# A change to a kernel

A Trainium2 kernel in Tile. Each change is traced through the code before it is run; then its result is given, and at the end why.

## The inputs

From the reference program:

~~~python
D_MODEL = 1024
BATCH = 1
SEQ = 512
DEPTH = 1
D_CONV = D_MODEL // 2
CONV_WIDTH = 31
M_INNER = D_MODEL // 2
M_HEADS = 4
M_HEAD_DIM = M_INNER // M_HEADS
QK_CONV_WIDTH = 4
CHUNK = 64
N_GROUPS = 4
E_PER_GROUP = 8
N_EXPERTS = N_GROUPS * E_PER_GROUP
TOP_K = 2
D_EXPERT = D_MODEL // 2
EXPERT_ROWS = 128
RMS_EPS = 1e-6
LN_EPS = 1e-5
IN_WIDTHS = (D_CONV, D_CONV, M_INNER, M_INNER, M_INNER, M_INNER, M_HEADS, M_HEADS, D_MODEL, D_MODEL)
D_IN = 2 * D_CONV + 4 * M_INNER + 2 * M_HEADS + 2 * D_MODEL
DEPTH_2 = 2
N_A_LAYERS = DEPTH_2 // 2
N_B_LAYERS = DEPTH_2 - N_A_LAYERS
A_HEADS = 8
A_DK = 128
A_DV = 128
A_CONV = 4
A_CHUNK = 64
A_QK = A_HEADS * A_DK
A_V = A_HEADS * A_DV
A_IN = 2 * A_QK + 2 * A_V + 2 * A_HEADS
B_HEADS = 16
B_KV_HEADS = 4
B_GROUP = B_HEADS // B_KV_HEADS
B_DH = 64
B_WINDOW = 128
B_BLOCK = 128
FFN_DIM = 2816
FFN_CONV = 3
EPS = 1e-6
_drawn_inputs = setup_inputs
def setup_inputs(seed=0):
    out = dict(first_inputs(seed))
    for name, value in second_inputs(seed + 1).items():
        if name != "x":
            out[name + "_2"] = value
    return out
def setup_inputs(seed=0):
    import zlib
    import numpy as np
    out = dict(_drawn_inputs(seed))
    spreads = {}
    factors = {'g_norm1': 6.671,
     'conv_dw_b': 5.256,
     'conv_ln_g': 8.0,
     'conv_ln_b': 6.669,
     'qk_conv_b': 7.338,
     'm_norm_g': 8.0,
     'g_norm2': 3.239,
     'b_rg': 8.0,
     'b_re': 8.0,
     'kv_norm_2': 3.631,
     'kv_b_2': 3.668,
     'b_norm_2': 6.147,
     'b_b_q_2': 8.0,
     'b_b_o_2': 9.834,
     'f_conv_b_2': 2.992,
     'b_sinks_2': 7.7}
    for name, (base, spread) in spreads.items():
        noise = np.random.default_rng([zlib.crc32(name.encode()), seed]).standard_normal(out[name].shape)
        drawn = base * np.exp(spread * noise) if base else spread * noise
        out[name] = __import__('jax').numpy.asarray(drawn.astype(out[name].dtype))
    for name, factor in factors.items():
        out[name] = (out[name] * factor).astype(out[name].dtype)
    return out
~~~

## The kernel

This version passes the check below. Parts that the changes do not touch are left out, as marked.

~~~python
from contextlib import ExitStack
import numpy as np
import concourse.bass as bass
import concourse.tile as tile
from concourse import mybir
from concourse.masks import make_identity
F32 = mybir.dt.float32
F32R = mybir.dt.float32r
I32 = mybir.dt.int32
U8 = mybir.dt.uint8
ACTF = mybir.ActivationFunctionType
ALU = mybir.AluOpType
AX = mybir.AxisListType
PSUM = bass.MemoryType.PSUM
DRAM = bass.MemoryType.DRAM
T = 512
NT = 4
D = 1024
KD = 8
EPS = 1e-6
class Net:
    def __init__(self, ctx, tc, a):
        self.ctx, self.tc, self.nc, self.a = ctx, tc, tc.nc, a
        self.pools = {}
        self.n = 0
    def pool(self, name, bufs=1, space=None, ctx=None):
        kw = {} if space is None else {"space": space}
        p = (ctx or self.ctx).enter_context(self.tc.tile_pool(name=name, bufs=bufs, **kw))
        self.pools[name] = p
        return p
    def tl(self, pool, tag, shape, dt=F32, bufs=None):
        self.n += 1
        kw = {} if bufs is None else {"bufs": bufs}
        return self.pools[pool].tile(shape, dt, tag=tag, name=f"{tag}_{self.n}", **kw)
    def act(self, dt=F32, shape=(128, T)):
        return self.tl("act", "act", list(shape), dt)
    def small(self, shape, dt=F32, tag="small"):
        n = 1
        for x in shape[1:]:
            n *= x
        if n >= 64:
            return self.act(dt, shape)
        return self.tl("small", f"{tag}{shape[1:]}{dt}", list(shape), dt)
    def const(self, name, shape, dt=F32):
        return self.pools["cst"].tile(list(shape), dt, name=name, tag=name)
# ... lines 46 to 63 left out
    def res(self):
        return self.tl("res", "res", [128, T])
    def mm_ps(self):
        return self.tl("ps", "mm", [128, T], F32, bufs=3)
    def wk_ps(self):
        return self.tl("ps", "wk", [128, T], F32, bufs=self.n_wk)
    def raw(self, src, n):
        t = self.tl("raw", "raw", [128, 2048])
        self.nc.sync.dma_start(out=t[:, :n], in_=src)
        return t
    def split_w(self, src, n):
        hi = self.tl("w", "whi", [128, 1024], F32R)
        lo = self.tl("w", "wlo", [128, 1024], F32R)
        self.split(hi[:, :n], lo[:, :n], src)
        return hi, lo
    def split(self, hi, lo, src):
        self.nc.scalar.copy(out=hi, in_=src)
        self.nc.vector.tensor_tensor(out=lo, in0=src, in1=hi.bitcast(F32), op=ALU.subtract)
    def split_act(self, src, scale=None):
        hi, lo = self.act(F32R), self.act(F32R)
        if scale is None:
            self.split(hi, lo, src)
        else:
            self.nc.scalar.activation(out=hi, in_=src, func=ACTF.Copy, scale=scale)
            self.nc.vector.scalar_tensor_tensor(
                out=lo, in0=src, scalar=scale, in1=hi.bitcast(F32), op0=ALU.mult, op1=ALU.subtract)
        return hi, lo
    def dense(self, p, w, x, first=True, last=True, off=0):
        for _ in self.dense_steps(p, w, x, first, last, off):
            pass
    def dense_steps(self, p, w, x, first=True, last=True, off=0):
        wh, wl = w
        n = len(x)
        mm = self.nc.tensor.matmul
        for k, (xh, xl) in enumerate(x):
            s = slice(off + k * 128, off + (k + 1) * 128)
            mm(out=p, lhsT=wh[:, s], rhs=xh, start=first and k == 0, stop=False)
            yield
            mm(out=p, lhsT=wh[:, s], rhs=xl, start=False, stop=False)
            yield
            mm(out=p, lhsT=wl[:, s], rhs=xh, start=False, stop=last and k == n - 1)
            yield
    def rsqrt_cols(self, x, n, scale, eps):
        y = self.small([128, n], tag="rsqrt")
        for _ in self.rsqrt_steps(y, x, n, scale, eps):
            pass
        return y
    def rsqrt_steps(self, out, x, n, scale, eps):
        nc = self.nc
        v, i, y, h = self.small([128, n]), self.small([128, n], I32), self.small([128, n]), self.small([128, n])
        nc.vector.tensor_scalar(out=v, in0=x, scalar1=scale, scalar2=eps, op0=ALU.mult, op1=ALU.add)
        yield
        nc.vector.tensor_scalar(out=i, in0=v.bitcast(I32), scalar1=1, scalar2=None, op0=ALU.logical_shift_right)
# ... lines 117 to 131 left out
    def colsums(self, p, src, first=True, last=True, c0=0):
        for i in range(NT):
            self.nc.tensor.matmul(out=p[:, c0 + i:c0 + i + 1], lhsT=src[:, i * 128:(i + 1) * 128], rhs=self.ones,
                                  start=first and i == 0, stop=last and i == NT - 1)
    def sumsq(self, p, hs, gain=None, c0=0, first=True, last=True, direct=False):
        nc = self.nc
        acc = None
        for k, h in enumerate(hs):
            sq = self.act()
            nc.scalar.activation(out=sq, in_=h, func=ACTF.Square, scale=1.0 if gain is None else gain[:, k:k + 1])
            if direct:
                self.colsums(p, sq, first and k == 0, last and k == len(hs) - 1, c0)
# ... lines 144 to 150 left out
    def bcast_cols(self, r):
        p = self.wk_ps()
        for i in range(NT):
            self.nc.tensor.matmul(out=p[:, i * 128:(i + 1) * 128], lhsT=r[:, i:i + 1].to_broadcast([128, 128]),
                                  rhs=self.ident, start=True, stop=True)
        return p
    def bcast_sb(self, r):
        pb = self.bcast_cols(r)
        rb = self.act()
        self.nc.scalar.copy(out=rb, in_=pb)
        return rb
    def rms(self, hs, eps=EPS, direct=False):
        p = self.wk_ps()
        self.sumsq(p, hs, direct=direct)
        r = self.rsqrt_cols(p[:, :NT], NT, 1.0 / D, eps)
        return r, self.bcast_sb(r)
    def narrow(self, src, n, x):
# ... lines 168 to 183 left out
        return o
    def conv(self, z, taps, bias=None):
        nc = self.nc
        n = len(taps)
        y = self.act()
        if bias is None:
            nc.scalar.activation(out=y, in_=z, func=ACTF.Copy, scale=taps[n - 1])
        else:
            nc.scalar.activation(out=y, in_=z, func=ACTF.Identity, scale=taps[n - 1], bias=bias)
        for j in range(n - 1):
            s = n - 1 - j
# ... lines 195 to 197 left out
    def ffn(self, hs, gain, w_up, taps, bias, w_down):
# ... lines 199 to 201 left out
        NP = 22
        for half in range(2):
            av = []
            for i in range(half * 11, half * 11 + 11):
                w = self.raw(w_up(i), 2048)
                ys = []
                for j in range(2):
# ... lines 209 to 213 left out
                    c = j * NP + i
                    ys.append(self.conv(z, [taps[:, t, c:c + 1] for t in range(3)], bias[:, c:c + 1]))
                g = self.act()
                nc.scalar.activation(out=g, in_=ys[0], func=ACTF.Silu)
# ... lines 218 to 221 left out
            for m in range(KD):
                w = self.raw(w_down(half, m), 1408)
                p = self.mm_ps()
                for k0, k1 in ((0, 6), (6, 11)):
                    wp = self.split_w(w[:, k0 * 128:k1 * 128], (k1 - k0) * 128)
                    self.dense(p, wp, av[k0:k1], first=k0 == 0, last=k1 == 11)
                h = self.res()
                nc.vector.tensor_tensor(out=h, in0=p, in1=hs[m], op=ALU.add)
# ... lines 230 to 246 left out
class Delta:
# ... lines 248 to 263 left out
    def rows(self, name, p, n):
        nc = self.nc
        t = self.pools["act"].tile([40, T], F32R, tag=name, name=name, bufs=1)
        nc.gpsimd.memset(t.bitcast(F32), 0.0)
        nc.scalar.copy(out=t[0:n], in_=p[0:n])
        nc.vector.tensor_tensor(out=t[32:32 + n], in0=p[0:n], in1=t[0:n].bitcast(F32), op=ALU.subtract)
        return t
    def row_bcast(self, p, rows, h):
        self.nc.tensor.matmul(out=p, lhsT=self.pick[:, h:h + 1].to_broadcast([40, 128]), rhs=rows, start=True, stop=True)
    def delta(self, x2, gf, x, sums, w_gate16, w_head, taps, dtB, alogB, onorm, w_out):
# ... lines 274 to 286 left out
        G = {}
        for n in ("beta", "nbeta", "gc", "gl", "egc", "ek", "egl"):
            G[n] = self.const("dl_" + n, [128, NT, 8])
        th = self.small([128, NT, 8])
        nc.scalar.activation(out=th, in_=ba[:, :, 0:8], func=ACTF.Tanh, scale=0.5)
        nc.vector.tensor_scalar(out=G["beta"], in0=th, scalar1=0.5, scalar2=0.5, op0=ALU.mult, op1=ALU.add)
        nc.vector.tensor_scalar(out=G["nbeta"], in0=G["beta"], scalar1=-1.0, scalar2=None, op0=ALU.mult)
        ea = self.small([128, 8])
        self.tc.keep_in_program_order(nc.scalar.activation(out=ea, in_=alogB, func=ACTF.Exp))
        xa = self.small([128, NT, 8])
        nc.vector.tensor_tensor(out=xa, in0=ba[:, :, 8:16], in1=dtB.unsqueeze(1).to_broadcast([128, NT, 8]), op=ALU.add)
# ... lines 298 to 313 left out
        nc.vector.tensor_tensor(out=d, in0=G["gl"], in1=G["gc"], op=ALU.subtract)
        nc.scalar.activation(out=G["egc"], in_=G["gc"], func=ACTF.Exp)
        nc.scalar.activation(out=G["egl"], in_=G["gl"], func=ACTF.Exp)
        nc.scalar.activation(out=G["ek"], in_=d, func=ACTF.Exp)
        self.G = G
        for _ in qkv(0):
            pass
        rb1 = self.bcast_sb(r1)
        on = []
# ... lines 323 to 331 left out
        def finish():
            k, p, wp = todo.pop(0)
            self.dense(p, wp, on[7:], first=False, off=7 * 128)
            t, h = self.act(), self.res()
            nc.vector.scalar_tensor_tensor(out=t, in0=x2[k], scalar=gf[:, k:k + 1], in1=rb1, op0=ALU.mult, op1=ALU.mult)
            nc.vector.tensor_tensor(out=h, in0=p, in1=t, op=ALU.add)
            new.append(h)
# ... lines 339 to 354 left out
    def softplus(self, x, shape):
# ... lines 356 to 358 left out
        nc.scalar.activation(out=a, in_=x, func=ACTF.Abs)
        nc.scalar.activation(out=e, in_=a, func=ACTF.Exp, scale=-1.0)
        nc.vector.tensor_scalar(out=d, in0=e, scalar1=2.0, scalar2=None, op0=ALU.add)
        q = n()
# ... lines 363 to 381 left out
    def dl_tile(self, w):
        nc = self.nc
        wp = self.split_w(w, 1024)
        p = self.mm_ps()
        self.dense(p, wp, self.dl_x)
        z = self.act()
        nc.vector.tensor_tensor(out=z, in0=p, in1=self.dl_rb, op=ALU.mult)
        return z
# ... lines 390 to 406 left out
    def dl_gates(self, w_head, ot, on):
        nc = self.nc
        for h in range(8):
# ... lines 410 to 417 left out
            for n in range(NT):
                c = slice(n * 128, n * 128 + 128)
                nc.tensor.transpose(out=pt[:, c], in_=ot[h][:, c], identity=self.ident)
            o = self.act()
# ... lines 422 to 424 left out
    def dl_pre(self, s, h):
        nc, G = self.nc, self.G
        mm = nc.tensor.matmul
        b3 = lambda t: t.rearrange("p (n c) -> p n c", n=NT)
        col = lambda n: G[n][:, :, h]
        bl = lambda t, n: t[:, n * 128:n * 128 + 128]
        p = self.wk_ps()
# ... lines 432 to 442 left out
        fe, fd = self.small([128, NT]), self.small([128, NT])
        nc.vector.scalar_tensor_tensor(out=fe, in0=rk, scalar=-1.0, in1=col("egc"), op0=ALU.mult, op1=ALU.mult)
        nc.vector.tensor_tensor(out=fd, in0=rk, in1=col("ek"), op=ALU.mult)
        pk = self.wk_ps()
        for n in range(NT):
# ... lines 448 to 461 left out
        for n in range(NT):
            nc.vector.tensor_scalar(out=bl(dt, n), in0=bl(pb, n), scalar1=G["gc"][:, n, h:h + 1], scalar2=0.0,
                                    op0=ALU.subtract, op1=ALU.min)
        nc.scalar.activation(out=dt, in_=dt, func=ACTF.Exp)
        DT = self.act()
        nc.gpsimd.affine_select(out=b3(DT), in_=b3(dt), pattern=[[0, NT], [1, 128]], compare_op=ALU.is_ge, fill=0.0,
                                base=0, channel_multiplier=-1)
        eg = self.act()
        nc.scalar.activation(out=eg, in_=pb, func=ACTF.Exp)
        qd = self.act()
        nc.vector.tensor_tensor(out=qd, in0=s["q"], in1=eg, op=ALU.mult)
# ... lines 473 to 506 left out
        def put(t, l, j, p):
            m = self.masks[:, 2 * l + j].rearrange("p (g c) -> p g c", c=1 << l)
            nc.vector.copy_predicated(out=half(t, l, j), mask=m.unsqueeze(1).to_broadcast([128, NT, 64 >> l, 1 << l]),
                                      data=p)
# ... lines 511 to 544 left out
    def dl_scan(self, s, h, ot):
# ... lines 546 to 548 left out
        bl = lambda t, n: t[:, n * 128:n * 128 + 128]
        po = self.tl("ps", "po", [128, T], F32, bufs=1)
        S = None
        for n in range(NT):
# ... lines 553 to 558 left out
            if n:
                mm(out=bl(po, n), lhsT=bl(s["qd"], n), rhs=S, start=True, stop=False)
            mm(out=bl(po, n), lhsT=bl(s["aT"], n), rhs=vn, start=n == 0, stop=True)
            if n < NT - 1:
                pS = pv[:, 128:256]
# ... lines 564 to 568 left out
                else:
                    nc.vector.tensor_copy(out=S2, in_=pS)
                S = S2
            yield
        ss = self.small([128, NT])
        for n in range(NT):
            j = self.tl("small", "s128", [128, 128], F32, bufs=6)
            nc.scalar.activation(out=j, in_=bl(po, n), func=ACTF.Square, accum_out=ss[:, n:n + 1])
        t, t2 = self.small([128, NT]), self.small([128, NT])
        nc.vector.tensor_tensor(out=t, in0=ss, in1=s["rq"], op=ALU.mult)
        nc.vector.tensor_tensor(out=t2, in0=t, in1=s["rq"], op=ALU.mult)
        ro = self.rsqrt_cols(t2, NT, 1.0 / 128, EPS)
        f = self.small([128, NT])
        nc.vector.tensor_tensor(out=f, in0=ro, in1=s["rq"], op=ALU.mult)
        o = self.act()
        nc.vector.tensor_tensor(out=b3(o), in0=b3(po), in1=f.unsqueeze(2).to_broadcast([128, NT, 128]), op=ALU.mult)
        ot[h] = o
        yield
NB = 16
FILL = 12 * [(4, 4, 4)] + 3 * [(4, 4, 3)] + 4 * [(2, 2, 2)]
class Attn:
    def attn_consts(self):
        nc = self.nc
        d = self.const("distM", [128, 256])
        nc.gpsimd.iota(d, pattern=[[-1, 256]], base=128, channel_multiplier=1,
                       allow_small_or_imprecise_dtypes=True)
        nc.gpsimd.affine_select(out=d, in_=d, pattern=[[-1, 256]], compare_op=ALU.is_ge, fill=1e30,
                                base=128, channel_multiplier=1)
        nc.gpsimd.affine_select(out=d, in_=d, pattern=[[1, 256]], compare_op=ALU.is_ge, fill=1e30,
                                base=-1, channel_multiplier=-1)
        self.distM = d
        self.qscale = self.const("qscale", [128, KD])
        self.nslope = self.const("nslope", [128, 16])
        for h in range(16):
            slope = 2.0 ** (-(h + 1) / 2)
            nc.gpsimd.memset(self.nslope[:, h:h + 1], -slope)
            o = 64 * (h % 2)
            nc.gpsimd.memset(self.qscale[o:o + 64, h // 2:h // 2 + 1], 0.125 / slope)
    def attn(self, hs, g_kv, g_q, w_k, b_k, w_v, bvB, w_q, b_q, sinkB, w_o, b_o):
        nc = self.nc
        mm = nc.tensor.matmul
        x = [self.split_act(hs[k], g_kv[:, k:k + 1]) for k in range(KD)]
        r, rb = self.rms(hs)
        bq = self.small([128, KD])
        nc.vector.tensor_tensor(out=bq, in0=b_q, in1=self.qscale, op=ALU.mult)
        nsink = self.small([128, 16])
        nc.vector.tensor_scalar(out=nsink, in0=sinkB, scalar1=-1.0, scalar2=None, op0=ALU.mult)
        kk = [None] * 4
        w = self.raw(w_k, 2048)
        for j in range(2):
            wp = self.split_w(w[:, j * 1024:(j + 1) * 1024], 1024)
            p = self.mm_ps()
            self.dense(p, wp, x)
            z = self.act()
            nc.vector.tensor_tensor(out=z, in0=p, in1=rb, op=ALU.mult)
            for e in range(2):
                t = kk[2 * j + e] = self.act()
                for o in range(2):
                    nc.scalar.activation(out=t[64 * o:64 * o + 64], in_=z[64 * e:64 * e + 64], func=ACTF.Identity,
                                         bias=b_k[64 * e:64 * e + 64, j:j + 1])
        xq = [self.split_act(hs[k], g_q[:, k:k + 1]) for k in range(KD)]
        w = self.raw(w_v, 2048)
        wv = [self.split_w(w[:, j * 1024:(j + 1) * 1024], 1024) for j in range(2)]
        vt = []
        for i in range(NT):
            p = self.mm_ps()
            for k in range(KD):
                xh, xl = x[k]
                wh, wl = wv[k // 4]
                ws = slice((k % 4) * 256, (k % 4) * 256 + 256)
                ts = slice(i * 128, i * 128 + 128)
                mm(out=p[:, :256], lhsT=xh[:, ts], rhs=wh[:, ws], start=k == 0, stop=False)
                mm(out=p[:, :256], lhsT=xh[:, ts], rhs=wl[:, ws], start=False, stop=False)
                mm(out=p[:, :256], lhsT=xl[:, ts], rhs=wh[:, ws], start=False, stop=k == KD - 1)
            if i % 2 == 0:
                v2 = self.act()
            v = v2[:, (i % 2) * 256:(i % 2) * 256 + 256]
            nc.vector.scalar_tensor_tensor(out=v, in0=p[:, :256], scalar=r[:, i:i + 1], in1=bvB,
                                           op0=ALU.mult, op1=ALU.add)
            vt.append(v)
        qs, oT, new, held, raws = {}, [], [], {}, {}
        def weights(src, m):
            if m % 2 == 0:
                raws[0] = self.raw(src(m // 2), 2048)
            return self.split_w(raws[0][:, (m % 2) * 1024:(m % 2) * 1024 + 1024], 1024)
        def prep(kind, m):
            if kind < 2:
                return weights(w_q if kind == 0 else w_o, m)
        def turn(kind, m, wp):
            if kind == 0:
                p = self.mm_ps()
                yield from self.dense_steps(p, wp, xq)
                z = self.act()
                nc.vector.tensor_tensor(out=z, in0=p, in1=rb, op=ALU.mult)
                q = self.act()
                nc.scalar.activation(out=q, in_=z, func=ACTF.Identity, scale=self.qscale[:, m:m + 1],
                                     bias=bq[:, m:m + 1])
                qs[m] = q
            elif kind == 1:
                held[m] = self.mm_ps(), wp
                yield from self.dense_steps(held[m][0], wp, oT[:4], last=False)
            else:
                yield from self.dense_steps(*held[m], oT[4:6], first=False, last=False, off=512)
        def turns(units):
            w = prep(*units[0])
            for u, nxt in zip(units, units[1:] + [None]):
                w2 = prep(*nxt) if nxt else None
                yield from turn(*u, w)
                w = w2
        def fill(n):
            for _ in range(n):
                next(work, None)
        work = turns([(0, m) for m in range(KD)] + [(1, m) for m in range(3)] + [(2, m) for m in range(3)])
        with self.tc.manual_schedule(engines={mybir.EngineType.PE}):
            fill(49)
            st = {}
            for i in range(NB + 3):
                if i < NB:
                    g, n = divmod(i, NT)
                    if n == 0:
                        oT += [(self.act(F32R), self.act(F32R)) for _ in range(2)]
                    st[i] = dict(g=g, n=n)
                    self.attn_scores(st[i], [qs[2 * g], qs[2 * g + 1]], kk[g], nsink, sinkB)
                fill(FILL[i][0])
                if 0 <= i - 1 < NB:
                    self.attn_turn(st[i - 1])
                fill(FILL[i][1])
                if 0 <= i - 2 < NB:
                    self.attn_values(st[i - 2], vt)
                fill(FILL[i][2])
                if 0 <= i - 3:
                    self.attn_out(st.pop(i - 3), oT)
            for _ in work:
                pass
        for m in range(KD):
            if m in held:
                p, wp = held[m]
                self.dense(p, wp, oT[6:], first=False, off=768)
            else:
                wp = weights(w_o, m)
                p = self.mm_ps()
                self.dense(p, wp, oT)
            h = self.res()
            nc.vector.scalar_tensor_tensor(out=h, in0=p, scalar=b_o[:, m:m + 1], in1=hs[m], op0=ALU.add, op1=ALU.add)
            new.append(h)
        return new
    def attn_scores(self, s, qs, kk, nsink, sinkB):
        nc = self.nc
        g, n = s["g"], s["n"]
        nk = 256 if n else 128
        k0 = (n - 1) * 128 if n else 0
        dm = self.distM[:, 256 - nk:]
        qt = slice(n * 128, n * 128 + 128)
        mx = self.small([128, 4])
        ss = s["s"] = []
        for j in range(2):
            p = self.wk_ps()
            t = self.act()
            for o in range(2):
                h = 2 * j + o
                c = slice(o * 256, o * 256 + nk)
                r = slice(64 * o, 64 * o + 64)
                nc.tensor.matmul(out=p[:, c], lhsT=qs[j][r, qt], rhs=kk[r, k0:k0 + nk], start=True, stop=True)
                nc.vector.tensor_tensor_reduce(out=t[:, c], in0=p[:, c], in1=dm, scale=1.0, scalar=-3e38,
                                               op0=ALU.subtract, op1=ALU.max, accum_out=mx[:, h:h + 1])
            ss.append(t)
        hsl = slice(4 * g, 4 * g + 4)
        nm = self.small([128, 4])
        nc.vector.tensor_tensor(out=mx, in0=mx, in1=self.nslope[:, hsl], op=ALU.mult)
        nc.vector.tensor_tensor(out=nm, in0=mx, in1=nsink[:, hsl], op=ALU.min)
        es = self.small([128, 4])
        nc.vector.tensor_tensor(out=es, in0=nm, in1=sinkB[:, hsl], op=ALU.add)
        den = self.small([128, 4])
        for j in range(2):
            for o in range(2):
                c = slice(o * 256, o * 256 + nk)
                hh = 2 * j + o
                nc.scalar.activation(out=ss[j][:, c], in_=ss[j][:, c], func=ACTF.Exp,
                                     scale=2.0 ** (-(4 * g + hh + 1) / 2), bias=nm[:, hh:hh + 1], accum_out=den[:, hh:hh + 1])
        nc.scalar.activation(out=es, in_=es, func=ACTF.Exp)
        nc.vector.tensor_tensor(out=den, in0=den, in1=es, op=ALU.add)
        s["rd"] = self.small([128, 4])
        nc.vector.reciprocal(out=s["rd"], in_=den)
    def attn_turn(self, s):
        nc = self.nc
        nb = 2 if s["n"] else 1
        pts = s["p"] = []
        for j in range(2):
            pt = self.wk_ps()
            t = self.act()
            for o in range(2):
                for b in range(nb):
                    c = slice(o * 256 + b * 128, o * 256 + b * 128 + 128)
                    nc.tensor.transpose(out=pt[:, c], in_=s["s"][j][:, c], identity=self.ident)
            v = lambda x: x if nb == 2 else x.rearrange("p (o k) -> p o k", o=2)[:, :, :128]
            if j == 0:
                nc.vector.tensor_copy(out=v(t), in_=v(pt))
            else:
                nc.scalar.copy(out=v(t), in_=v(pt))
            pts.append(t)
    def attn_values(self, s, vt):
        nc = self.nc
        g, n = s["g"], s["n"]
        nb = 2 if n else 1
        po = self.wk_ps()
        for hh in range(4):
            for b in range(nb):
                c = slice((hh % 2) * 256 + b * 128, (hh % 2) * 256 + b * 128 + 128)
                nc.tensor.matmul(out=po[:, hh * 64:hh * 64 + 64], lhsT=s["p"][hh // 2][:, c],
                                 rhs=vt[n - nb + 1 + b][:, g * 64:g * 64 + 64], start=b == 0, stop=b == nb - 1)
        s["o"] = self.act()
        nc.vector.tensor_tensor(out=s["o"][:, :256].rearrange("p (h d) -> p h d", h=4),
                                in0=po[:, :256].rearrange("p (h d) -> p h d", h=4),
                                in1=s["rd"].unsqueeze(2).to_broadcast([128, 4, 64]), op=ALU.mult)
    def attn_out(self, s, oT):
        n = s["n"]
        qt = slice(n * 128, n * 128 + 128)
        pq = self.wk_ps()
        for j in range(2):
            self.nc.tensor.transpose(out=pq[:, j * 128:j * 128 + 128], in_=s["o"][:, j * 128:j * 128 + 128],
                                     identity=self.ident)
        for j in range(2):
            hi, lo = oT[2 * s["g"] + j]
            self.split(hi[:, qt], lo[:, qt], pq[:, j * 128:j * 128 + 128])
def chain(*gens):
    for g in gens:
        yield from g
class Mixer:
    def ada_step(self, acc, w, cs, k):
        nc = self.nc
        if k == 0:
            nc.vector.tensor_scalar(out=acc, in0=w, scalar1=cs[:, k:k + 1], scalar2=None, op0=ALU.mult)
        else:
            nc.vector.scalar_tensor_tensor(out=acc, in0=w, scalar=cs[:, k:k + 1], in1=acc, op0=ALU.mult, op1=ALU.add)
    def ada_sum(self, accs):
        p = self.wk_ps()
        for j, t in enumerate(accs):
            self.nc.tensor.matmul(out=p[:, j:j + 1], lhsT=t, rhs=self.ones, start=True, stop=True)
        return p
    def ada_put(self, mod, p, b_ada, c, n):
        self.nc.vector.tensor_tensor(out=mod[:, c:c + n], in0=p[:, :n], in1=b_ada[:, c:c + n], op=ALU.add)
    def ada_part(self, w_ada, parts, cs, b_ada, mod):
        for i in parts:
            acc = self.tl("ada", "acc", [128, 1024], F32, 1)
            for k in range(KD):
                w = self.tl("ada", "ada", [128, 1024])
                self.nc.sync.dma_start(out=w, in_=w_ada(i, k // 2)[:, (k % 2) * 1024:(k % 2) * 1024 + 1024])
                self.ada_step(acc, w, cs, k)
                yield
            p = self.ada_sum([acc[:, j * 128:j * 128 + 128] for j in range(8)])
            self.ada_put(mod, p, b_ada, i * 8, 8)
            yield
    def ada_first(self, w_ada, cs, b_ada, mod, g_norm1, g1, xs, ts):
        nc = self.nc
        p = self.wk_ps()
        self.sumsq(p, xs, direct=True)
        r = self.small([128, NT], tag="r")
        norm = self.rsqrt_steps(r, p[:, :NT], NT, 1.0 / D, EPS)
        acc = self.tl("ada", "acc", [128, 1024], F32, 1)
        for k in range(KD):
            if k % 2 == 0:
                w = self.raw(w_ada(1, k // 2), 2048)
            self.ada_step(acc, w[:, (k % 2) * 1024:(k % 2) * 1024 + 1024], cs, k)
            if k > 1:
                next(norm, None)
                next(norm, None)
        for _ in norm:
            pass
        rb = self.bcast_sb(r)
        p1 = self.ada_sum([acc[:, j * 128:j * 128 + 128] for j in range(8)])
        p0 = self.wk_ps()
        for q in range(2):
            w = self.raw(w_ada(0, q), 2048)
            for k in range(4 * q, 4 * q + 4):
                for j in range(4):
                    c = (k % 4) * T + j * 128
                    nc.tensor.matmul(out=p0[:, j:j + 1], lhsT=w[:, c:c + 128], rhs=cs[:, k:k + 1],
                                     start=k == 0 and j == 0, stop=k == KD - 1 and j == 3)
        acc = self.act()
        for k in range(KD):
            t = self.act()
            nc.vector.tensor_tensor(out=t, in0=xs[k], in1=rb, op=ALU.mult)
            ts.append(t)
            if k == 2:
                self.ada_put(mod, p1, b_ada, 8, 8)
                nc.vector.scalar_tensor_tensor(out=g1, in0=mod[:, 8:16], scalar=1.0, in1=g_norm1,
                                               op0=ALU.add, op1=ALU.mult)
            if k % 4 == 0:
                w = self.raw(w_ada(0, 2 + k // 4), 2048)
            self.ada_step(acc, w[:, (k % 4) * T:(k % 4 + 1) * T], cs, k)
        p2 = self.ada_sum([acc[:, j * 128:j * 128 + 128] for j in range(4)])
        self.ada_put(mod, p0, b_ada, 0, 4)
        self.ada_put(mod, p2, b_ada, 4, 4)
    def halved(self, name, t):
        o = self.const(name, t.shape)
        self.nc.vector.tensor_scalar(out=o, in0=t, scalar1=0.5, scalar2=None, op0=ALU.mult)
        return o
    def glu_conv(self, wab, x, taps, bias, us):
        nc = self.nc
        for i in range(4):
            w = self.raw(wab(i), 2048)
            zs = []
            for e in range(2):
                wp = self.split_w(w[:, e * 1024:(e + 1) * 1024], 1024)
                p = self.mm_ps()
                self.dense(p, wp, x)
                zs.append(p)
            sg = self.act()
            nc.scalar.activation(out=sg, in_=zs[1], func=ACTF.Tanh, scale=0.5)
            u = self.act()
            nc.vector.scalar_tensor_tensor(out=u, in0=sg, scalar=1.0, in1=zs[0], op0=ALU.add, op1=ALU.mult)
            us.append(u)
            yield
    def long_conv(self, us, taps, bias, ys):
        nc = self.nc
        n = 31
        for i in range(4):
            y = self.act()
            u = us[i]
            nc.vector.tensor_scalar(out=y, in0=u, scalar1=taps[:, n - 1, i:i + 1], scalar2=bias[:, i:i + 1],
                                    op0=ALU.mult, op1=ALU.add)
            for j in range(n - 1):
                s = n - 1 - j
                nc.vector.scalar_tensor_tensor(out=y[:, s:], in0=u[:, :T - s], scalar=taps[:, j, i:i + 1],
                                               in1=y[:, s:], op0=ALU.mult, op1=ALU.add)
                if j % 5 == 4:
                    yield
            ys.append(y)
            yield
    def conv_ln(self, ys, g, b, out):
        nc = self.nc
        p = self.wk_ps()
        for i in range(4):
            self.colsums(p, ys[i], i == 0, i == 3)
        mu = self.small([128, NT])
        nc.vector.tensor_scalar(out=mu, in0=p[:, :NT], scalar1=1.0 / 512, scalar2=None, op0=ALU.mult)
        mb = self.bcast_cols(mu)
        ds = []
        p = self.wk_ps()
        for i in range(4):
            d = self.act()
            nc.vector.tensor_tensor(out=d, in0=ys[i], in1=mb, op=ALU.subtract)
            ds.append(d)
        self.sumsq(p, ds)
        r = self.rsqrt_cols(p[:, :NT], NT, 1.0 / 512, 1e-5)
        rb = self.bcast_cols(r)
        for i in range(4):
            n = self.act()
            nc.vector.tensor_tensor(out=n, in0=ds[i], in1=rb, op=ALU.mult)
            s = self.act()
            nc.scalar.activation(out=s, in_=n, func=ACTF.Silu, scale=g[:, i:i + 1], bias=b[:, i:i + 1])
            out.append(self.split_act(s))
            yield
    def ml_gates(self, w8, x, bifB):
        nc = self.nc
        mm = nc.tensor.matmul
        p = self.narrow(w8, 8, x)
        z = self.small([128, NT, 8])
        nc.vector.tensor_tensor(out=z, in0=p[:, :32].rearrange("p (n c) -> p n c", n=NT),
                                in1=bifB.unsqueeze(1).to_broadcast([128, NT, 8]), op=ALU.add)
        nf = self.small([128, NT, 4])
        nc.vector.tensor_scalar(out=nf, in0=z[:, :, 4:8], scalar1=-1.0, scalar2=None, op0=ALU.mult)
        sp = self.softplus(nf, [128, NT, 4])
        c = self.small([128, NT, 4])
# ... lines 933 to 956 left out
        em = self.const("ml_em", [128, NT, 4])
        nc.scalar.activation(out=f2(em), in_=d, func=ACTF.Exp)
        self.ml_nu = self.const("ml_nu", [128, NT, 4])
        nc.vector.tensor_scalar(out=self.ml_nu, in0=u, scalar1=-1.0, scalar2=None, op0=ALU.mult)
        self.ml_u, self.ml_M, self.ml_em = u, self.rows("ml_rows", M, 4), em
    def ml_proj(self, s, h, w_kqv, x, taps, bias):
        nc = self.nc
        for j in range(2):
            n = 2 - j
            w = self.raw(w_kqv(h, j), n * 1024)
            for e in range(n):
# ... lines 968 to 972 left out
                if j == 0:
                    c = (4 if e == 0 else 0) + h
                    y = self.conv(z, [taps[:, i, c:c + 1] for i in range(4)], bias[:, c:c + 1])
                    o = self.act()
                    nc.scalar.activation(out=o, in_=y, func=ACTF.Silu)
# ... lines 978 to 987 left out
    def ml_head(self, s, h, g, out):
# ... lines 989 to 994 left out
        for n in range(NT):
            uc = self.ml_u[:, n, h:h + 1]
            wt = self.act()
            d = self.tl("small", "s128", [128, 128], F32, bufs=6)
            nc.scalar.activation(out=d, in_=bl(pM, n), func=ACTF.Relu, bias=self.ml_nu[:, n, h:h + 1])
            e = self.tl("small", "s128", [128, 128], F32, bufs=6)
            nc.scalar.activation(out=e, in_=d, func=ACTF.Exp, scale=-1.0)
            nc.gpsimd.affine_select(out=bl(wt, n), in_=e, pattern=[[1, 128]], compare_op=ALU.is_ge, fill=0.0,
                                    base=0, channel_multiplier=-1)
            if n < 3:
                nc.scalar.activation(out=wt[:, n * 128 + 128:], in_=pM[:, n * 128 + 128:], func=ACTF.Exp,
                                     scale=-1.0, bias=uc)
            pS = self.wk_ps()
            mm(out=pS[:, n * 128:], lhsT=bl(s["k"], n), rhs=s["q"][:, n * 128:], start=True, stop=True)
            P = self.act()
# ... lines 1010 to 1012 left out
            if n % 2:
                yield
        po, pd = self.wk_ps(), self.wk_ps()
        for n in range(NT):
            for m in range(n + 1):
                mm(out=bl(po, n), lhsT=bl(Ps[m], n), rhs=bl(s["v"], m), start=m == 0, stop=m == n)
            for m in range(n + 1):
                mm(out=pd[:, n:n + 1], lhsT=bl(Ps[m], n), rhs=self.ones, start=m == 0, stop=m == n)
# ... lines 1021 to 1028 left out
        for n in range(NT):
            nc.vector.bn_stats(out=st[:, n, :], in_=bl(po, n))
            nc.vector.bn_aggr(out=ag[:, n, :], in_=st[:, n, :])
        r2, vr = self.small([128, NT]), self.small([128, NT])
# ... lines 1033 to 1040 left out
        for n in range(NT):
            nc.scalar.activation(out=bl(ht, n), in_=bl(po, n), func=ACTF.Identity, scale=f[:, n:n + 1], bias=b[:, n:n + 1])
        pt = self.wk_ps()
        for n in range(NT):
            nc.tensor.transpose(out=bl(pt, n), in_=bl(ht, n), identity=self.ident)
        o = self.act()
        nc.scalar.activation(out=o, in_=pt, func=ACTF.Copy, scale=g[:, h:h + 1])
        out[h] = o
        yield
    def sig_tiles(self, ws, x, n, out):
        nc = self.nc
        for i in range(n // 2):
            w = self.raw(ws(i), 2048)
            for e in range(2):
                wp = self.split_w(w[:, e * 1024:(e + 1) * 1024], 1024)
                p = self.mm_ps()
                self.dense(p, wp, x)
                s = self.act()
                nc.scalar.activation(out=s, in_=p, func=ACTF.Tanh, scale=0.5)
                out.append(s)
                yield
    def mixer(self, c):
# ... lines 1063 to 1069 left out
        SP, DVE = mybir.EngineType.SP, mybir.EngineType.DVE
        with self.tc.manual_schedule(engines={SP}):
# ... lines 1072 to 1078 left out
            for k in range(KD):
                h = self.act()
                nc.scalar.activation(out=h, in_=ts[k], func=ACTF.Identity, scale=g1[:, k:k + 1], bias=mod[:, k:k + 1])
                x.append(self.split_act(h))
            us = []
# ... lines 1084 to 1138 left out
NE = 32
R = 84
GR = 3
BIG = 1024.0
FAR = 4096.0
class Moe:
    def moe_prep(self):
        nc = self.nc
        c = {}
        for name, n, pattern, base, ch in (("rev", NE, [[-1, NE]], NE, 0), ("slot", R, [[1, R]], -int(BIG), 0),
                                           ("tokv", NT, [[-256, NT]], int(FAR), -2)):
            c[name] = self.const(name, [128, n])
            nc.gpsimd.iota(c[name], pattern=pattern, base=base, channel_multiplier=ch, allow_small_or_imprecise_dtypes=True)
        self.rev, self.slot, self.tokv = c["rev"], c["slot"], c["tokv"]
        self.yd = self.pools["dram"].tile([2 * T, D], F32, name="yd")
        self.qd = self.pools["dram"].tile([128, NE * 8], F32, name="qd")
        self.od = self.pools["dram"].tile([128, 16], F32, name="od")
# ... lines 1156 to 1184 left out
    def moe_rows(self, x1, rb, hT):
        nc = self.nc
        hs = []
        def scaled(k):
            t, h = self.act(), self.act()
            nc.vector.tensor_tensor(out=t, in0=x1[k], in1=rb, op=ALU.mult)
            nc.scalar.activation(out=h, in_=t, func=ACTF.Identity, scale=self.gg2[:, k:k + 1], bias=self.sh2[:, k:k + 1])
            hs.append(h)
        for k in range(KD):
# ... lines 1194 to 1219 left out
    def router(self, r, out):
# ... lines 1221 to 1228 left out
        G, E = L[:, :, 0:4], L[:, :, 4:36]
# ... lines 1230 to 1242 left out
        yield from self.first_max(E1, NE, self.rev, m0, oh0)
        nc.vector.scalar_tensor_tensor(out=E2, in0=oh0, scalar=-1e38, in1=E1, op0=ALU.mult, op1=ALU.add)
        yield
        yield from self.first_max(E2, NE, self.rev, m1, oh1)
        OH, C = self.small([128, NT, NE]), self.small([128, NT + 1, NE])
# ... lines 1248 to 1256 left out
        one = self.ones.to_broadcast([128, 128])
        mm(out=pp[:, :128], lhsT=one, rhs=f2(C)[:, :128], start=False, stop=True)
        mm(out=pp[:, 128:128 + NE], lhsT=one, rhs=C[:, NT], start=True, stop=True)
        ps = self.act()
        nc.scalar.copy(out=ps[:, :128 + NE], in_=pp[:, :128 + NE])
        pp3 = pp[:, :128].rearrange("p (n e) -> p n e", n=NT)
        self.qv = self.act(shape=[128, NE, 8])
        by = lambda t: t.rearrange("p e n -> p n e")
        nc.vector.scalar_tensor_tensor(out=by(self.qv[:, :, 0:4]), in0=OH, scalar=-BIG, in1=pp3, op0=ALU.mult, op1=ALU.add)
        out.update(G=G, gm=gm, m0=m0, m1=m1, oh=(oh0, oh1), pp=ps)
        yield
    def router_rest(self, G, gm, m0, m1, oh, pp):
        nc = self.nc
        mm = nc.tensor.matmul
        d, eg = self.small([128, NT, 4]), self.small([128, NT, 4])
        se, pg, dm, ex, s1, rs = (self.small([128, NT], tag="wt") for _ in range(6))
        nc.vector.tensor_tensor(out=d, in0=G, in1=gm.unsqueeze(2).to_broadcast([128, NT, 4]), op=ALU.subtract)
        nc.scalar.activation(out=eg, in_=d, func=ACTF.Exp)
        nc.vector.tensor_reduce(out=se, in_=eg, axis=AX.X, op=ALU.add)
        nc.vector.reciprocal(out=pg, in_=se)
        wt = self.const("wtok", [128, NT, 2])
        nc.vector.tensor_tensor(out=dm, in0=m1, in1=m0, op=ALU.subtract)
        nc.scalar.activation(out=ex, in_=dm, func=ACTF.Exp)
        nc.vector.tensor_scalar(out=s1, in0=ex, scalar1=1.0, scalar2=None, op0=ALU.add)
        nc.vector.reciprocal(out=rs, in_=s1)
# ... lines 1282 to 1284 left out
        V = []
        pp3 = pp[:, :128].rearrange("p (n e) -> p n e", n=NT)
        pr = self.tl("ps", "gu", [128, T], F32, bufs=4)
        for j in range(2):
            t, q, v, s = self.small([128, NT, NE]), self.small([128, NT]), self.small([128, NT, NE]), self.act()
# ... lines 1290 to 1322 left out
    def places(self, s, q):
        self.nc.vector.tensor_tensor(out=s, in0=self.slot.unsqueeze(1).to_broadcast([128, NT, R]),
                                     in1=q.unsqueeze(2).to_broadcast([128, NT, R]), op=ALU.is_equal)
    def ex_rows(self, hT, qs, xs):
        nc = self.nc
        n = len(qs)
        s = self.tl("y", "s", [128, NT, GR * R], F32R)
        for i, q in enumerate(qs):
            self.places(s[:, :, i * R:(i + 1) * R], q)
        for k in range(KD):
            p = self.tl("ps", "xg", [128, T], F32, bufs=2)
            for e in range(2):
                for i in range(NT):
# ... lines 1336 to 1342 left out
    def three(self, outs, l, w, first, last):
        (lh, ll), (wh, wl) = l, w
        for p, (x, y) in enumerate(((lh, wh), (lh, wl), (ll, wh))):
            for i, o in enumerate(outs):
                self.nc.tensor.matmul(out=o[:R], lhsT=x, rhs=y[:, i * T:(i + 1) * T], start=first and p == 0,
                                      stop=last and p == 2)
    def ex_up(self, xs, w_gu, side=lambda q: None):
        nc = self.nc
        pg = self.tl("ps", "gu", [128, T], F32, bufs=4)
        pu = self.tl("ps", "gu", [128, T], F32, bufs=4)
        for q in range(4):
            w = self.raw(w_gu(q), 2048)
# ... lines 1355 to 1364 left out
    def ex_turn(self, a):
        nc = self.nc
        p = self.tl("ps", "xg", [128, T], F32, bufs=2)
        for k in range(4):
            nc.tensor.transpose(out=p[:, k * R:(k + 1) * R], in_=a[:R, k * 128:k * 128 + 128], identity=self.ident[:R, :R])
        ah, al = self.act(F32R), self.act(F32R)
        self.split(ah[:, :4 * R], al[:, :4 * R], p[:, :4 * R])
        return ah, al
    def ex_down(self, a, w_dn, rows):
        nc = self.nc
        ah, al = a
        ys = [self.tl("ps", "py", [128, T], F32, bufs=2) for _ in range(2)]
        for q in range(2):
            w = self.raw(w_dn(q), 2048)
# ... lines 1379 to 1394 left out
        def side(q):
            nonlocal t
            next(rows, None)
            if q == 1 and a is not None:
                t = self.ex_turn(a)
# ... lines 1400 to 1413 left out
    def moe_more(self, hT, w_gu, w_dn):
# ... lines 1415 to 1417 left out
        with tc.For_i(0, n) as i:
# ... lines 1419 to 1424 left out
            for s in self.ex_rows(hT, [q], x):
                pass
            p = self.tl("ps", "gu", [128, T], F32, bufs=4)
            for t in range(NT):
                nc.tensor.matmul(out=p[:R, 0:1], lhsT=s[:, t, :R].bitcast(F32), rhs=qv[:, 4 + t:5 + t],
# ... lines 1430 to 1433 left out
    def moe_combine(self, x1, mod, gf, gain):
# ... lines 1435 to 1448 left out
        sums = self.wk_ps()
        def first(j):
            for i in range(NT):
                a, b = ys[j, i, 0], ys[j, i, 1]
                nc.scalar.activation(out=a, in_=a, func=ACTF.Copy, scale=self.wt[:, i, 0:1])
                nc.vector.scalar_tensor_tensor(out=b, in0=b, scalar=self.wt[:, i, 1:2], in1=a, op0=ALU.mult, op1=ALU.add)
        def second(k):
            p = self.mm_ps() if k % 2 else self.wk_ps()
            for i in range(NT):
                c = (k % 4) * 128
                nc.tensor.transpose(out=p[:, i * 128:i * 128 + 128], in_=ys[k // 4, i, 1][:, c:c + 128], identity=self.ident)
            t = self.res()
            nc.vector.scalar_tensor_tensor(out=t, in0=p, scalar=mod[:, 40 + k:41 + k], in1=x1[k], op0=ALU.mult,
                                           op1=ALU.add)
            x2.append(t)
        def third(k):
            x.append(self.split_act(x2[k], gg[:, k:k + 1]))
            sq = self.act()
            nc.scalar.activation(out=sq, in_=x2[k], func=ACTF.Square)
            for i in range(NT):
                nc.tensor.matmul(out=sums[:, 2 * i:2 * i + 2], lhsT=sq[:, i * 128:i * 128 + 128], rhs=g2[:, k],
                                 start=k + i == 0, stop=k == KD - 1 and i == NT - 1)
# ... lines 1471 to 1480 left out
    def two_norms(self, sums):
        nc = self.nc
        sv = sums[:, :8].rearrange("p (n c) -> p c n", c=2)
        v = self.small([128, 2, NT])
        t = self.small([128, NT])
        nc.vector.tensor_scalar(out=v[:, 0], in0=sv[:, 0], scalar1=1.0 / D, scalar2=EPS, op0=ALU.mult, op1=ALU.add)
        nc.vector.tensor_scalar(out=t, in0=v[:, 0], scalar1=EPS, scalar2=None, op0=ALU.mult)
        nc.vector.scalar_tensor_tensor(out=v[:, 1], in0=sv[:, 1], scalar=1.0 / D, in1=t, op0=ALU.mult, op1=ALU.add)
        rr = self.rsqrt_cols(v.rearrange("p c n -> p (c n)"), 8, 1.0, 0.0)
        return rr[:, 0:4], rr[:, 4:8]
VEC = [("c", 8), ("b_ada", 48), ("g_norm1", 8), ("g_norm2", 8), ("g_final", 8), ("dw_b", 4), ("ln_g", 4), ("ln_b", 4),
# ... lines 1492 to 1494 left out
ROW = [("b_if", 8), ("b_r", 36), ("dt", 8), ("alog", 8), ("sink", 16), ("b_v", 256)]
def views(t, spec):
    out, o = {}, 0
    for name, n in spec:
        out[name] = t[:, o:o + n]
        o += n
    return out
class Kernel(Net, Delta, Attn, Mixer, Moe):
    def run(self):
# ... lines 1504 to 1508 left out
        row = self.const("row", [128, nr])
        def load_consts():
            nc.sync.dma_start(out=vec[:, 64:], in_=a["vec"][:, 64:])
            nc.sync.dma_start(out=row, in_=a["row"].to_broadcast([128, nr]))
# ... lines 1513 to 1521 left out
        two = lambda n: lambda i: a[n][i]
        c.update(xT=a["xT"], w_ada=lambda i, q: a["w_ada"][i, q], w_if=a["w_if"],
                 w_kqv=lambda h, j: a["w_kq"][h] if j == 0 else a["w_v"][h])
        for n in ("w_glu", "w_o", "w_ga", "w_gb", "w_ab", "w_out"):
            c[n] = two(n)
        with ExitStack() as ph:
            self.pool("act", 42, ctx=ph)
            hT = []
            with ExitStack() as q:
                self.pool("ada", 3, ctx=q)
                self.pool("ps", 1, PSUM, ctx=q)
                self.n_wk = 5
                x1, mod = self.mixer(c)
# ... lines 1535 to 1538 left out
            with ExitStack() as q:
                self.pool("ps", 1, PSUM, ctx=q)
                self.moe_experts(hT, a["w_gu"], a["w_dn"], lambda: self.router_rest(**rt))
                self.moe_more(hT, a["w_gu"], a["w_dn"])
        with ExitStack() as ph:
            self.pool("act", 50, ctx=ph)
            with ExitStack() as q:
                self.pool("ps", 1, PSUM, ctx=q)
                self.n_wk = 4
                x2, x, sums = self.moe_combine(x1, mod, c["g_final"], c["a_norm"])
                hs = self.delta(x2, c["g_final"], x, sums, a["a_g"], two("a_h"), c["a_w"], c["dt"],
                                c["alog"], c["a_onorm"], two("a_o"))
            with ExitStack() as q:
                self.pool("ps", 1, PSUM, ctx=q)
                self.n_wk = 5
                for l in range(2):
# ... lines 1555 to 1571 left out
    def tiles(w):
        k, n = w.shape
        return w.reshape(k // 128, 128, n // 128, 128).transpose(2, 1, 0, 3).reshape(n // 128, 128, k)
    def pairs(t):
        return t.reshape(len(t) // 2, 2, 128, -1).transpose(0, 2, 1, 3).reshape(len(t) // 2, 128, -1)
# ... lines 1577 to 1580 left out
    at = tiles(aw[:, :4096])
# ... lines 1582 to 1613 left out
def kernel(**inputs):
# ... lines 1615 to 1618 left out
    for name, x in host_layout({k: np.asarray(v) for k, v in inputs.items()}).items():
        arrays[f"in_{name}_dram"] = x
        args[name] = nc.dram_tensor(f"in_{name}_dram", x.shape, mybir.dt.from_np(x.dtype), kind="ExternalInput").ap()
    args["out"] = nc.dram_tensor("out_0_dram", (KD, 128, T), F32, kind="ExternalOutput").ap()
# ... lines 1623 to 1627 left out
~~~

## The check

Each version is built for the chip and then run in the instruction-level simulator with its race detector on. The run must end, and the outputs must be finite and agree with the reference within bounds. A version can fail by a data race, a semaphore race, a deadlock, NaN or inf, wrong values, a read of memory that it has not written, or a refusal by the build. The simulator fills memory that was never written with NaN and refuses most reads of bytes that still belong to an earlier tile. Tile gives a tile its slot at its first write; tiles of one tag take their slots in the order in which the code first writes them, while other ready work may be reordered; a deadlock over slots is found when the kernel is built.

## Change 1, to the kernel above

~~~diff
--- before.py
+++ after.py
@@ -721,15 +721,19 @@
         qt = slice(n * 128, n * 128 + 128)
         mx = self.small([128, 4])
         ss = s["s"] = []
+        col = [slice(o * 256, o * 256 + nk) for o in range(2)]
+        ps = []
         for j in range(2):
             p = self.wk_ps()
+            for o in range(2):
+                r = slice(64 * o, 64 * o + 64)
+                nc.tensor.matmul(out=p[:, col[o]], lhsT=qs[j][r, qt], rhs=kk[r, k0:k0 + nk], start=True, stop=True)
+            ps.append(p)
+        for j in range(2):
             t = self.act()
             for o in range(2):
                 h = 2 * j + o
-                c = slice(o * 256, o * 256 + nk)
-                r = slice(64 * o, 64 * o + 64)
-                nc.tensor.matmul(out=p[:, c], lhsT=qs[j][r, qt], rhs=kk[r, k0:k0 + nk], start=True, stop=True)
-                nc.vector.tensor_tensor_reduce(out=t[:, c], in0=p[:, c], in1=dm, scale=1.0, scalar=-3e38,
+                nc.vector.tensor_tensor_reduce(out=t[:, col[o]], in0=ps[j][:, col[o]], in1=dm, scale=1.0, scalar=-3e38,
                                                op0=ALU.subtract, op1=ALU.max, accum_out=mx[:, h:h + 1])
             ss.append(t)
         hsl = slice(4 * g, 4 * g + 4)
~~~

### Trace

1. The diff has one hunk, in `attn_scores`.
 - `col` holds the two column slices that `c` held. For nk=256 they are 0:256 and 256:512; for nk=128 they are 0:128 and 256:384.
 - The first new loop takes two `wk` PSUM tiles (`ps[0]`, `ps[1]`) and issues all four score matmuls.
 - The second loop takes the two `act` tiles and issues the four `tensor_tensor_reduce`, which read `ps[j]` and write `t` and `mx`.
 - Tags, shapes and semaphore handling by the code are otherwise unchanged.

2. Names and indices. At j=0, o=1, `r` is 64:128, the output is `ps[0][:, 256:512]`, and the operands are `qs[0][64:128, qt]` and `kk[64:128, k0:k0+nk]`. The reduce at j=1, o=1 has h=3, reads `ps[1][:, col[1]]` and writes `mx[:, 3:4]`. `ps` is a local list, and `self.tl("ps", ...)` uses a string, so nothing is shadowed. Values and columns match the old code.

3. Is every byte written before it is read? For n=0, nk=128, the reduces write columns 0:128 and 256:384 of `t`. `attn_turn` with nb=1 transposes only those blocks, and `v` copies only `[:, :, :128]`. That closes on the slices.

4. Can the `wk` slots deadlock? `self.tl("ps", "wk", ..., bufs=self.n_wk)` has five slots in this phase, beside three `mm` slots: eight banks. Per trip the `wk` order is two scores, two turns, one values, one out, as before. The PE stream also keeps its order j0o0, j0o1, j1o0, j1o1 under `manual_schedule`. Matmul j1o0 needs only a slot freed by an older tile: there are five slots, and the readers of every older `wk` tile but `ps[0]` were all traced earlier. `ps[0]` need not be freed for `ps[1]`. The `act` first writes stay t0, t1. No cycle arises here.

5. Do the two `start=True` matmuls in one bank harm each other? Each is a single, complete group (`start=True, stop=True`). The second clears only written-bits of the bank, not the first's data, and nothing accumulates on those columns afterwards. Values survive this rule.

6. What stands between the two matmuls of one bank? Old stream at j=0:
 - PE writes `p[:, 0:256]` from partitions 0:64.
 - DVE reads `p[:, 0:256]`.
 - PE writes `p[:, 256:512]` from partitions 64:128.
 Tile orders two engines on one bank of a tensor, so the second matmul waited for the reduce, which had waited for the first matmul. The two PE writes were therefore separated by a full completion.
 In the new stream the DVE read moves behind both matmuls, and with it goes that wait. The matmuls become neighbours on PE, with no instruction from `fill` between them.

7. Does PE queue order suffice for them? Operands start at partition 0 and at partition 64 with 64 rows each, so the row tiles are (0,0) and (64,0). The Trainium skill's tensor engine page states that matmuls in distinct row groups run concurrently, starting about 4 ns apart. Its PSUM page states that different row tiles may not access one PSUM bank at the same time, that software must keep them apart, and that two such writes into one bank and quadrant raise `PSUM_COLLISION` at four or more columns. Here each writes 128 or 256 fp32 columns over all 128 partitions of one 2 KiB bank (512 fp32). Disjoint columns do not help: the unit is bank and quadrant. Completion in program order does not stop the streaming from overlapping either.

8. Does Tile put in a wait of its own? Between two TensorE instructions it relies on queue order alone, which does not cover different row tiles. The columns are also disjoint, so there is no data dependency between the pair. The conflict remains open.

9. Which trips? First trip, i=0 (g=0, n=0): both matmuls of `ps[0]` have 128 columns, rows 0:64 then 64:128, one bank. A middle trip, i=6 (g=1, n=2): 256 columns each. Last, i=15 (g=3, n=3): the same as the middle trip. Within each trip j0o1 to j1o0 changes bank, so only the pair inside one `ps[j]` collides: 32 pairs over 16 trips.

10. The DVE side: the first reduce on `ps[0]` now follows both matmuls by the same-bank rule, and the `ps[1]` matmuls may run beside it in another bank. That part is sound.

11. Weighing: indices, coverage, slots and written-bits close. The open fault is the pair of row-tile writes into one bank, met at the first score tile and repeated at every trip. The forecast is a PSUM bank conflict; the remaining doubt is whether the detector models concurrent row tiles.

Verdict before the run: it fails with a data race (chance of passing: 21 in 100).

### Result

The version failed with a data race.

~~~text
PsumBankConflict: PSUM bank conflict (core 0): PE WRITE(wk_4023_17343) and the earlier PE WRITE(wk_4023_17343) both use PSUM bank 3, partitions 0-31, and nothing orders them: the earlier instruction is PE instruction #8749 and engine PE is only synchronized with PE instructions through #8723. PSUM collision: two Tensor Engine matmuls from different row tiles (stationary operands at SBUF partitions 0 and 64, tiling mode 64x128) write the same PSUM bank quadrant (partitions 0-127 and 0-127) without ordering. The PE array runs different row tiles of one tiling mode concurrently; on trn2 this is NRT error 1004 (PSUM_COLLISION) at 4 or more fp32 columns per matmul and silently wrong sums at 1-2 columns.
Prior Instruction I-17344 :  PE Matmult wait:S[Activation_49]>=1389 out=[dt.float32@wk_4023_17343_set:[[512, 128], [1, 128]]] in=[dt.float32@act_3966_17065_set:[[512, 64], [1, 128]], dt.float32@act_4008_17295_set:[[512, 64], [1, 128]]] start_tensor_calc=True stop_tensor_calc=True tile_size=(64, 128) tile_position=(0, 0) 
Current Instruction I-17345 :  PE Matmult out=[dt.float32@wk_4023_17343_set+256:[[512, 128], [1, 128]]] in=[dt.float32@act_3966_17065_set+32768:[[512, 64], [1, 128]], dt.float32@act_4008_17295_set+32768:[[512, 64], [1, 128]]] start_tensor_calc=True stop_tensor_calc=True tile_size=(64, 128) tile_position=(64, 0)  update:S[PE_49]+=3
~~~

## Trying a fix

Steps 6 to 9 found this fault: I-17344 at tile_position (0, 0) and I-17345 at (64, 0) are the two halves of one `ps[j]`, wk_4023_17343 in bank 3. A repair must keep row tiles in separate banks; indexing `ps` by `o` needs no extra tile.

~~~diff
--- before.py
+++ after.py
@@ -724,9 +724,9 @@
         col = [slice(o * 256, o * 256 + nk) for o in range(2)]
         ps = []
-        for j in range(2):
+        for o in range(2):
             p = self.wk_ps()
-            for o in range(2):
-                r = slice(64 * o, 64 * o + 64)
-                nc.tensor.matmul(out=p[:, col[o]], lhsT=qs[j][r, qt], rhs=kk[r, k0:k0 + nk], start=True, stop=True)
+            r = slice(64 * o, 64 * o + 64)
+            for j in range(2):
+                nc.tensor.matmul(out=p[:, col[j]], lhsT=qs[j][r, qt], rhs=kk[r, k0:k0 + nk], start=True, stop=True)
             ps.append(p)
         for j in range(2):
@@ -734,5 +734,5 @@
             for o in range(2):
                 h = 2 * j + o
-                nc.vector.tensor_tensor_reduce(out=t[:, col[o]], in0=ps[j][:, col[o]], in1=dm, scale=1.0, scalar=-3e38,
+                nc.vector.tensor_tensor_reduce(out=t[:, col[o]], in0=ps[o][:, col[j]], in1=dm, scale=1.0, scalar=-3e38,
                                                op0=ALU.subtract, op1=ALU.max, accum_out=mx[:, h:h + 1])
             ss.append(t)
~~~

Each `ps[o]` now takes two matmuls of one row tile, which queue order separates; the other row tile writes another bank. The reduce for head `2 * j + o` reads `ps[o][:, col[j]]` and still writes `t[:, col[o]]`, so later code sees the same layout. The count stays at two `wk` tiles per trip. Both are now held until the second `j`, a small slot risk with five slots. A pass is likely. Chance of passing: 93 in 100.

The patched version passed the check.

The run confirms that one row tile per bank passes the check; the patched version was not run on a chip. The patch cures the fault and keeps all four matmuls ahead of the reduces. The second reduce now needs `ps[1]`, and `ps[0]` is held until the third. Separate banks are one repair, not the only one as the try says: an ordering between the two row tiles of one bank also serves, as the read between them did in the passing kernel. "two `wk` tiles per trip" is true per `attn_scores` call; a middle trip takes six. The five slots rest on left-out lines. The printed code shows no other place to mend.

## Why change 1 failed

The deciding rule is in the message and on the PSUM page of the Trainium skill: different row tiles of one tiling mode must not write one bank quadrant unordered, and queue order on TensorE does not cover that. In the passing kernel the `tensor_tensor_reduce` between the two matmuls protected them.

A chip is harmed too: the PSUM page measures error 1004 at four or more columns, and here there are 128 or 256.

The trace in hindsight. The forecast was right, and the cause is the real one. Steps 6 to 8 decided it, and they hold.

The doubt in step 11, whether the detector models concurrent row tiles, is settled by the message. The pass of the patched version agrees with step 10, which found the reduces after the matmuls sound. Step 4's five slots rest on where `attn` is called, which is in left-out lines; the steps that decided the forecast do not rest on such lines.

When a change batches matmuls that an evacuating read used to separate, compare the start partitions of their operands for each PSUM bank: different row tiles of one tiling mode that write one bank and quadrant need an ordering of their own, and disjoint columns do not supply it.
